# A hybrid layer joining RWKV recurrence and differential attention between projections

A Trainium2 kernel in raw Bass, and a series of changes to it. Each change is traced through the code, then its result is given.

The sync engine streams `w_in` in units into the four slots of `w_raw`; the scalar engine copies each unit into `w_hi`, the GPSIMD engine writes the remainder into `w_lo`, and the tensor engine multiplies `w_hi` with `hn_hi` and `hn_lo`, and `w_lo` with `hn_hi`, into PSUM. Iterations 0 to 16 follow `ITER`: while one head pair is projected, the pair projected before it goes through the RWKV or attention work, which the tensor, scalar and GPSIMD engines interleave with the unit loop, and the vector engine runs without one, through generators sorted by place. A last phase multiplies by `w_out`, moves four banks per pass into `proj_out`, normalises, adds `x` and stores. Engines are ordered by explicit semaphores: `arrived`, `hi_done`, `lo_done` and `unit_used` guard the weight ring, and `Steps` orders neighbouring instructions of one engine.

## The inputs

The reference program's inputs, by name, type and shape:

~~~text
x: float32 [1, 512, 2048]
meta_tokens: float32 [16, 2048]
pre_norm_w: float32 [1, 2048]
w_in: float32 [1, 2048, 8320]
rwkv_mu: float32 [1, 3200]
rwkv_w0: float32 [1, 1024]
rwkv_w_up: float32 [1, 64, 1024]
rwkv_a0: float32 [1, 1024]
rwkv_a_up: float32 [1, 64, 1024]
rwkv_k_k: float32 [1, 1024]
rwkv_k_a: float32 [1, 1024]
rwkv_r_k: float32 [1, 16, 64]
rwkv_gn_w: float32 [1, 1024]
rwkv_gn_b: float32 [1, 1024]
diff_lam_q1: float32 [1, 64]
diff_lam_k1: float32 [1, 64]
diff_lam_q2: float32 [1, 64]
diff_lam_k2: float32 [1, 64]
diff_subln_w: float32 [1, 128]
w_out: float32 [1, 2048, 2048]
post_norm_w: float32 [1, 2048]
~~~

## The kernel

This version passes the check below. Parts that the changes do not touch are left out, as marked.

~~~python
import math
import numpy as np
import concourse.bass as bass
from concourse import mybir
from contextlib import ExitStack
F32 = mybir.dt.float32
F32R = mybir.dt.float32r
F16 = mybir.dt.float16
ALU = mybir.AluOpType
ACT = mybir.ActivationFunctionType
AX = mybir.AxisListType.X
P = 128
D = 2048
SEQ = 512
META = 16
L = SEQ + META
KT = D // P
RW = 1024
NP_ = RW // P
HD = 64
CH = 64
PAD = CH - META
TP = PAD + L
NC = TP // CH
TG = 5
TPX = TG * P
GC = 3
NG = NC // GC
UK = 4
UPT = KT // UK
RING = 4
AHEAD = 3
LORA_COL = 3 * RW
G_COL = LORA_COL + P
ATT_COL = G_COL + RW
TILE_COLS = {"rwkv": (RW, 2 * RW, 0, G_COL),
             "attn": (ATT_COL, ATT_COL + RW, ATT_COL + 2 * RW, ATT_COL + 3 * RW)}
FULL = {"rwkv": (True, True, True, False), "attn": (False, True, True, False)}
N_TILES = 1 + 4 * 2 * NP_
SUB = 64
EDGE = 248
EPS, GN_EPS, SUB_EPS = 1e-6, 64e-5, 1e-5
LAM0 = 0.8 - 0.6 * math.exp(0.0)
C_DECAY = math.exp(-0.5)
NEG = -3.0e38
PC = {}
# ... lines 47 to 51 left out
N_PAR = _n
# ... lines 53 to 85 left out
LEVELS = 6
# ... lines 87 to 93 left out
def hybrid_layer(nc, x, meta_tokens, pre_norm_w, w_in, rwkv_mu, rwkv_w0, rwkv_w_up, rwkv_a0, rwkv_a_up,
                 rwkv_k_k, rwkv_k_a, rwkv_r_k, rwkv_gn_w, rwkv_gn_b, lam_q1, lam_k1, lam_q2, lam_k2,
                 subln_w, w_out, post_norm_w, c32_dram, c16_dram, rope_dram, out):
    ctx = ExitStack()
    with ctx:
        def sb(name, shape, dt=F32):
            return ctx.enter_context(nc.sbuf_tensor(name, shape, dt))
        def sem(name):
            return ctx.enter_context(nc.semaphore(name))
        hn_hi = sb("hn_hi", [P, KT, L], F32R)
        hn_lo = sb("hn_lo", [P, KT, L], F32R)
        w_raw = sb("w_raw", [P, RING, UK * P])
        w_hi = sb("w_hi", [P, RING, UK * P], F32R)
        w_lo = sb("w_lo", [P, RING, UK * P], F32R)
        big = sb("big", [P, 4 * D])
        c32 = sb("c32", [P, C32_W])
# ... lines 110 to 126 left out
        ARENA = 16180
        arena = sb("arena", [P, ARENA])
        taken = {}
        def carve(stage, name, n, dt=F32):
            at = taken.get(stage, 0)
            words = n if dt is F32 else n // 2
            taken[stage] = at + words
            assert taken[stage] <= ARENA, (stage, name, taken[stage])
            v = arena[:, at:at + words]
            return v if dt is F32 else v.bitcast(dt)
# ... lines 137 to 155 left out
        def two(name, n, dt=F32):
            return [carve("rwkv", f"{name}{b}", n, dt) for b in range(2)]
# ... lines 158 to 209 left out
        x_again = [carve("end", f"x_again{b}", D) for b in range(2)]
        sq_junk = carve("end", "sq_junk", SEQ)
        sq_sum = carve("end", "sq_sum", 16)
        sq_tot = carve("end", "sq_tot", 8)
        xin = big[:].rearrange("p (t d) -> p t d", t=4)
        ymix = big[:].rearrange("p (k t) -> p k t", k=KT)
        proj_out = xin
        def c32v(name):
            at, w = C32[name]
            return c32[:, at:at + w]
        def c16v(k):
            return c16[:, k * P:(k + 1) * P]
        ident, ident16, neg16 = c32v("ident"), c16v(0), c16v(1)
        level_masks = c16[:, 2 * P:].rearrange("p (l t) -> p l t", l=LEVELS)
        tiles = [ctx.enter_context(nc.psum_tensor(f"tile{b}", [P, 1024], F32)) for b in range(2)]
        ma = ctx.enter_context(nc.psum_tensor("ma", [P, 1024], F32))
        mb = ctx.enter_context(nc.psum_tensor("mb", [P, 1024], F32))
        S = {}
        def s(name):
            if name not in S:
                S[name] = sem(name)
            return S[name]
        arrived = [sem(f"arrived{b}") for b in range(RING)]
        block = ctx.enter_context(nc.Block())
        INV_STEPS = 18
        CHAIN_STEPS = 11
        def inv_at(g, step):
            return 14 + 12 * g + 12 * step / INV_STEPS
        def chain_at(g, step):
            return 26 + 12 * g + 12 * step / CHAIN_STEPS
        def attn_stage_at(gn):
            return 11 if gn else 1
        def attn_at(gn, qi):
            return (16 if gn else 6) + 14 * qi
        def column(table, at, i):
            return table[:, at + i:at + i + 1] if isinstance(i, int) else table[:, bass.ds(i + at, 1)]
        def out_banks(n):
            a, b = (tiles[0], tiles[1]) if n % 2 == 0 else (ma, mb)
            return [a[:, 0:512], a[:, 512:1024], b[:, 0:512], b[:, 512:1024]]
        def squares(act, n):
            for t in range(4):
                act.wait_ge(s("out_taken"), 4 * n + t + 1)
                if n + t:
                    act.wait_ge(s("out_sq"), 4 * n + t)
                nc.scalar.activation(sq_junk, proj_out[:, t, n * SEQ:(n + 1) * SEQ], ACT.Square,
                                     accum_out=sq_sum[:, 4 * t + n:4 * t + n + 1]).then_inc(s("out_sq"), 1)
        def upto(gens, place):
            while True:
                due = [g for g in gens if g[1] is not None and g[1] <= place]
                if not due:
                    return
                g = min(due, key=lambda g: g[1])
                g[1] = next(g[0], None)
        def begin(*gens):
            return [[g, next(g, None)] for g in gens]
        def unit_of(i, k):
            return i * 16 + (UPT + k)
        class Steps:
            def __init__(self, eng, name):
                self.eng, self.sm, self.n = eng, s(name), 0
            def __call__(self, ins):
                self.n += 1
                ins.then_inc(self.sm, 1)
                self.eng.wait_ge(self.sm, self.n)
            def quiet(self, ins):
                self.n += 1
                ins.then_inc(self.sm, 1)
            def clear(self):
                if self.n:
                    self.eng.wait_ge(self.sm, self.n)
                    self.eng.sem_clear(self.sm)
                self.n = 0
        ITER = ([(0, "rwkv", None, False), (1, "rwkv", "rwkv", False)], (2, 8, "rwkv", "rwkv", True),
                [(8, "attn", "rwkv", True), (9, "attn", "attn", True)], (10, 16, "attn", "attn", False),
                [(16, None, "attn", False)])
        def iterations(eng, body):
            for part in ITER:
                if isinstance(part, list):
                    for i, proj, work, gn in part:
                        body(i, proj, work, gn)
                else:
                    lo, hi, proj, work, gn = part
                    with eng.Fori(lo, hi) as i:
                        body(i, proj, work, gn)
        @block.sync
        def _(sp):
            sp.dma_start(par_rows[0:25, :], rwkv_mu[0].rearrange("(r c) -> r c", c=P)).then_inc(s("par_in"), 16)
            for name, src in (("a0", rwkv_a0[0]), ("k_k", rwkv_k_k[0]), ("k_a", rwkv_k_a[0]), ("gn_w", rwkv_gn_w[0]),
                              ("gn_b", rwkv_gn_b[0]), ("r_k", rwkv_r_k[0].rearrange("h d -> (h d)")),
                              ("pre", pre_norm_w[0]), ("sub", subln_w[0])):
                rows = src.shape[0] // P
                sp.dma_start(par_rows[PC[name]:PC[name] + rows, :],
                             src.rearrange("(r c) -> r c", c=P)).then_inc(s("par_in"), 16)
            xs = x[0].rearrange("(t p) d -> p t d", p=P)
            for t in range(4):
                sp.dma_start(xin[:, t, :], xs[:, t, :]).then_inc(s("x_in"), 16)
            sp.dma_start(xm[0:META, :], meta_tokens).then_inc(s("meta_in"), 16)
            sp.dma_start(c32[:], c32_dram).then_inc(s("const_in"), 16)
            sp.dma_start(c16[:], c16_dram).then_inc(s("const_in"), 16)
            for n, v in enumerate((lam_q1, lam_k1, lam_q2, lam_k2)):
                sp.dma_start(lam_in[:, n * HD:(n + 1) * HD],
                             v[0:1, :].broadcast_to([P, HD])).then_inc(s("lam_in"), 16)
            def load_unit(slot, col, rows0):
                src = w_in[0, rows0:rows0 + UK * P, col].rearrange("(k p) c -> p k c", p=P)
                sp.dma_start(w_raw[:, slot, :].rearrange("p (k c) -> p k c", k=UK),
                             src).then_inc(arrived[slot], 16)
            for h in range(UPT):
                load_unit(h, slice(LORA_COL, LORA_COL + P), h * UK * P)
            def body(i, proj, work, gn):
                if proj is None:
                    return
                first = 0 if proj == "rwkv" else NP_
                for k in range(16):
                    if k == 4 and isinstance(i, int) and i == 9:
                        sp.wait_ge(s("s_taken"), NP_ * NC)
                        sp.wait_ge(s("y_done"), NP_ * NG)
                        sp.dma_start(cos_t, rope_dram[:, 0:L]).then_inc(s("rope_in"), 16)
                        sp.dma_start(sin_t, rope_dram[:, L:2 * L]).then_inc(s("rope_in"), 16)
                    lora_next = k == 7 and proj == "rwkv"
                    q, h = divmod(k, UPT)
                    at = i * P + (TILE_COLS[proj][q] - first * P)
                    col = bass.ds(at if isinstance(i, int) else sp.snap(at), P)
                    sp.wait_ge(s("lo_done"), unit_of(i, k) - (RING - 1))
                    if lora_next and isinstance(i, int) and i == 0:
                        sp.wait_ge(s("zeroed"), 1)
                    elif lora_next:
                        sp.wait_ge(s("z_added"), i)
                        sp.wait_ge(s("a_done"), i)
                    load_unit(h, col, h * UK * P)
                    if lora_next:
                        c = slice(0, P) if isinstance(i, int) and i == 0 else bass.ds(i * P, P)
                        sp.dma_start(wu[0:HD, :], rwkv_w_up[0, :, c]).then_inc(s("lora_w_in"), 16)
                        sp.dma_start(au[HD:P, :], rwkv_a_up[0, :, c]).then_inc(s("lora_w_in"), 16)
                        sp.dma_start(w0b, rwkv_w0[0:1, c].broadcast_to([P, P])).then_inc(s("lora_w_in"), 16)
            iterations(sp, body)
            def out_units(n):
                for k in range(KT):
                    src = w_out[0, k * P:(k + 1) * P, bass.ds(n * SEQ, SEQ)]
                    sp.wait_ge(s("lo_done"), n * KT + (UPT * N_TILES + k - (RING - 1)))
                    sp.dma_start(w_raw[:, k % RING, :], src
                                 ).then_inc(arrived[k % RING], 16)
            out_units(0)
            sp.wait_ge(s("o_made"), NP_)
            sp.dma_start(post_b, post_norm_w[0:1, :].broadcast_to([P, D])).then_inc(s("post_in"), 16)
            for b in range(2):
                sp.dma_start(x_again[b], xs[:, b, :]).then_inc(s(f"x_back{b}"), 16)
            with sp.Fori(1, 4) as n:
                out_units(n)
            outs = out[0].rearrange("(t p) d -> p t d", p=P)
            for t in range(4):
                sp.wait_ge(s("out_made"), t + 1)
                sp.dma_start(outs[:, t, :], proj_out[:, t, :]).then_inc(s("out_stored"), 16)
                if t < 2:
                    sp.dma_start(x_again[t], xs[:, t + 2, :]).then_inc(s(f"x_back{t}"), 16)
            sp.wait_ge(s("out_stored"), 64)
        @block.tensor
        def _(pe):
            mm = nc.tensor.matmul
            def product(n, o, lhs, rhs, first=True, last=True):
                return mm(o, lhs, rhs, start=first, stop=last)
            pe.wait_ge(s("const_in"), 32)
            pe.wait_ge(s("par_in"), 16 * 9)
            nc.tensor.transpose(ma[:, 0:N_PAR], par_rows[0:N_PAR, :], ident[0:N_PAR, 0:N_PAR]
                                ).then_inc(s("par_turned"), 1)
            pe.wait_ge(s("par_made"), 1)
            for t in range(5):
                pe.wait_ge(s("x_normed"), t + 1)
            for k in range(KT):
                o = (ma, mb)[k % 2]
                if k >= 2:
# ... lines 380 to 391 left out
                last.then_inc(s("x_turned"), 1)
            def feature_tile(o, slot, h, kk_, full):
                kt = h * UK + kk_
                cols = slice(kk_ * P, (kk_ + 1) * P)
                parts = (((EDGE, 0, L // 2), (512, L // 2, L // 2)) if full else ((0, META, SEQ),))
                for w, t in ((w_hi, hn_hi), (w_hi, hn_lo), (w_lo, hn_hi)):
                    for at, tok, n in parts:
                        last = mm(o[:, at:at + n], w[:, slot, cols], t[:, kt, tok:tok + n],
                                  start=(kt == 0 and w is w_hi and t is hn_hi),
                                  stop=(kt == KT - 1 and w is w_lo))
                return last
            pe.wait_ge(s("hn_lo_made"), KT)
            for h in range(UPT):
                pe.wait_ge(s("lo_done"), h + 1)
                for c in range(UK):
                    last = feature_tile(tiles[0], h, h, c, True)
                last.then_inc(s("unit_used"), 1)
            def gn_pe(i, work):
                n = i - 1
# ... lines 411 to 428 left out
            def stage_pe(i, gn):
# ... lines 430 to 432 left out
                pe.wait_ge(s("lora_w_in"), n * 48)
                if not (isinstance(i, int) and i == 1):
                    pe.wait_ge(s("inv_taken"), (n - 1) * NG)
                    pe.wait_ge(s("s_taken"), (n - 1) * NC)
# ... lines 437 to 465 left out
            def inv_pe(i, g):
# ... lines 467 to 499 left out
                for l in range(1, LEVELS):
# ... lines 501 to 506 left out
                    for c in range(GC):
                        mm(ma[:, 512 + c * P:512 + (c + 1) * P], lv[:, (l * GC + c) * P:(l * GC + c + 1) * P],
                           bl(x16, c), start=True, stop=False)
                        last = mm(ma[:, 512 + c * P:512 + (c + 1) * P], ident16, ident16, start=False, stop=True)
                    last.then_inc(s("zz_done"), 1)
                    yield inv_at(g, 5 + 2 * l)
# ... lines 513 to 543 left out
            def chain_pe(i, g):
                b = g % 2
                n = i * NG + (g + 1 - NG)
                for c in range(GC):
# ... lines 548 to 561 left out
                    mm(o, apad[:, ch, :], state, start=True, stop=False)
                    mm(o, ak_t[b][:, c * P:(c + 1) * P], vb, start=False, stop=True).then_inc(s("g_done"), 1)
                    yo = mb[:, 512 + c * CH:512 + (c + 1) * CH]
                    if ch > 0:
# ... lines 566 to 579 left out
            def attn_stage_pe(i, gn):
# ... lines 581 to 594 left out
                yield at + 3
                pe.wait_ge(s("roped"), n * 2 - 1)
                for m in range(4):
                    nc.tensor.transpose(ma[:, m * P:(m + 1) * P], xr[:, m * P:(m + 1) * P], ident)
                nc.tensor.transpose(ma[0:META, 512:512 + P], xr[:, 512:L], ident).then_inc(s("vt_turned"), 1)
            def attn_pe(i, gn):
                n = i - NP_
                for qi in range(4):
# ... lines 603 to 606 left out
                    if qi == 0:
                        pe.wait_ge(s("roped"), n * 2)
                        pe.wait_ge(s("vt_taken"), n * 2)
                    else:
# ... lines 611 to 647 left out
                last.then_inc(s("o_turned"), 1)
            def body(i, proj, work, gn):
                gens = []
                if work == "rwkv":
                    gens = [stage_pe(i, gn)] + ([gn_pe(i, work)] if gn else [])
                    for g in range(NG):
                        gens += [chain_pe(i, g), inv_pe(i, g)]
                elif work == "attn":
                    gens = ([gn_pe(i, work)] if gn else []) + [attn_stage_pe(i, gn), attn_pe(i, gn)]
                gens = begin(*gens)
                for k in range(16):
                    q, h = divmod(k, UPT)
                    if proj is not None:
                        u = unit_of(i, k)
                        g = i * 4 + (q + 1)
                        if h == 0 and not (isinstance(i, int) and i == 0 and q == 0):
                            pe.wait_ge(s("tile_freed"), g - 1)
                        pe.wait_ge(s("lo_done"), u + 1)
                    for c in range(UK):
                        if proj is not None:
                            last = feature_tile(tiles[(q + 1) % 2], h, h, c, FULL[proj][q])
                            if c == UK - 1:
                                last.then_inc(s("unit_used"), 1)
                        upto(gens, k * UK + c)
                upto(gens, 1000)
            iterations(pe, body)
            pe.wait_ge(s("y_lo"), KT)
            pe.wait_ge(s("tile_freed"), N_TILES)
            pe.wait_ge(s("o_made"), NP_)
            for n in range(4):
                banks = out_banks(n)
                if n >= 2:
                    pe.wait_ge(s("out_taken"), 4 * (n - 1))
                for k in range(KT):
                    pe.wait_ge(s("lo_done"), UPT * N_TILES + n * KT + k + 1)
                    for t in range(4):
                        y = slice(t * P, (t + 1) * P)
                        mm(banks[t], hn_hi[:, k, y], w_hi[:, k % RING, :], start=(k == 0), stop=False)
                        mm(banks[t], hn_hi[:, k, y], w_lo[:, k % RING, :], start=False, stop=False)
                        last = mm(banks[t], hn_lo[:, k, y], w_hi[:, k % RING, :], start=False, stop=(k == KT - 1))
                    last.then_inc(s("unit_used"), 1)
        @block.scalar
        def _(act):
            A = nc.scalar.activation
            steps = Steps(act, "act_step")
            def split_hi(u, slot, turn):
                act.wait_ge(arrived[slot], turn * 16)
                if not (isinstance(u, int) and u < RING):
                    act.wait_ge(s("unit_used"), u - (RING - 1))
                nc.scalar.copy(w_hi[:, slot, :], w_raw[:, slot, :]).then_inc(s("hi_done"), 1)
            for t in range(5):
                act.wait_ge(s("x_in" if t < 4 else "meta_in"), 64 if t < 4 else 16)
# ... lines 700 to 702 left out
                rows = P if t < 4 else META
                A(junk[0:rows, :], v, ACT.Square, accum_out=norm_s[0:rows, t:t + 1]).then_inc(s("norm_sq"), 1)
            for t in range(5):
                v = xin[:, t, :] if t < 4 else xm[0:META, :]
# ... lines 707 to 720 left out
            for u in range(UPT, UPT + AHEAD):
                split_hi(u, u % RING, 2)
            act.wait_ge(s("unit_used"), UPT)
            act.wait_ge(s("zeroed"), 1)
            A(lora[:, PAD:TP], tiles[0][:, EDGE:EDGE + L], ACT.Copy, scale=om_mu[:, 24:25]).then_inc(s("lora_base"), 1)
            act.wait_ge(s("tile_freed"), 1)
            A(lora[0:HD, PAD:TP], lora[0:HD, PAD:TP], ACT.Tanh).then_inc(s("lora_made"), 1)
            def tile_act(i, proj, work):
                if proj == "rwkv":
                    for q, (xt, mu) in enumerate(((xk, 8), (xv, 16), (xr, 0))):
                        yield 16 * q + 15.5
                        act.wait_ge(s("unit_used"), i * 16 + (8 + 4 * q))
                        if work == "rwkv":
                            act.wait_ge(s("bonus_taken"), i)
# ... lines 735 to 737 left out
                yield 63.5
                act.wait_ge(s("unit_used"), i * 16 + 20)
                A(tanh_g[:], tiles[0][:, 0:SEQ], ACT.Tanh, scale=0.5).then_inc(s("gate_tanh"), 1)
            def gn_act(i):
                n = i - 1
                yield 3.5
                act.wait_ge(s("centre_done"), n)
                act.wait_ge(s("tile_freed"), i * 4 + 1)
                A(t512, mb[:, 0:SEQ], ACT.Copy).then_inc(s("centre_taken"), 1)
                A(t512b, mb[:, 0:SEQ], ACT.Square).then_inc(s("centre_taken"), 1)
                yield 7
                act.wait_ge(s("gn_powed"), n)
                A(t512b.rearrange("p (m d) -> p m d", d=HD), gn_pow.unsqueeze(2).broadcast_to([P, 8, HD]),
                  ACT.Copy).then_inc(s("gn_spread"), 1)
            def stage_act(i, gn):
# ... lines 753 to 765 left out
                act.wait_ge(s("tile_freed"), i * 4 - 2)
                A(tmp[:, 0:TP], xk[:], ACT.Square, scale=column(par, PC["k_k"], i - 1)).then_inc(s("sq_made"), 1)
                yield 8
                act.wait_ge(s("kk_powed"), n)
# ... lines 770 to 781 left out
            def inv_act(i, g):
                b = g % 2
                n = i * NG + (g + 1 - NG)
                W = GC * P
# ... lines 786 to 823 left out
            def attn_act(i, gn):
# ... lines 825 to 836 left out
                for qi in range(4):
# ... lines 838 to 852 left out
                    act.wait_ge(s("o_taken"), c)
                    A(o_sq[:, qi * P:(qi + 1) * P], o_sb[:, qi * P:(qi + 1) * P], ACT.Square).then_inc(s("o_squared"), 1)
                at = attn_at(gn, 3)
                yield at + 13
# ... lines 857 to 859 left out
            def split_y_act():
                act.wait_ge(s("unit_used"), UPT * N_TILES)
                for k in range(KT):
                    yield 4 * k + 2 if k < KT - 1 else 200
                    act.wait_ge(s("y_made" if k < NP_ else "o_made"), k % NP_ + 1)
                    A(hn_hi[:, k, 0:SEQ], ymix[:, k, :], ACT.Copy).then_inc(s("y_hi"), 1)
            def body(i, proj, work, gn):
                gens = []
                if work == "rwkv":
                    gens = [stage_act(i, gn)] + ([gn_act(i)] if gn else [])
                    for g in range(NG):
                        gens += [chain_act(i, g), inv_act(i, g)]
                elif work == "attn":
                    gens = ([gn_act(i)] if gn else []) + [attn_act(i, gn)]
                if proj is not None:
                    gens.append(tile_act(i, proj, work))
                else:
                    gens.append(split_y_act())
                gens = begin(*gens)
                for k in range(16):
                    if proj is not None:
                        split_hi(unit_of(i, k + AHEAD), (k + AHEAD) % RING, i * 4 + (2 + (k + AHEAD) // UPT))
                    upto(gens, k * UK + 3)
                upto(gens, 1000)
                steps.clear()
# ... lines 885 to 894 left out
        def _(pool):
            T = nc.gpsimd.tensor_tensor
            def split_lo(u, slot):
                pool.wait_ge(s("hi_done"), u + 1)
                T(w_lo[:, slot, :], w_raw[:, slot, :], w_hi[:, slot, :].bitcast(F32),
                  ALU.subtract).then_inc(s("lo_done"), 1)
            nc.gpsimd.memset(power[:], -0.5).then_inc(s("power_made"), 1)
            pool.wait_ge(s("power_made"), 1)
# ... lines 903 to 909 left out
            def powed(done, out_, in_, w, name, n):
                pool.wait_ge(s(done), n)
                T(out_[:, 0:w], in_[:, 0:w], power[:, 0:w], ALU.pow).then_inc(s(name), 1)
            def stage_pool(i):
                yield 7.5
                powed("n2_taken", kk_pow, kk_small, 2 * TG, "kk_powed", i)
            def gn_pool(i):
                yield 6
                powed("var_taken", gn_pow, gn_small, 8, "gn_powed", i - 1)
            def attn_pool(i, gn):
                yield attn_at(gn, 3) + 12.7
                powed("ovar_taken", at_pow, at_var, 4, "o_powed", i - NP_)
            def body(i, proj, work, gn):
                gens = []
                if work == "rwkv":
                    gens.append(stage_pool(i))
                if gn:
                    gens.append(gn_pool(i))
                if work == "attn":
                    gens.append(attn_pool(i, gn))
                gens = begin(*gens)
                for k in range(16):
                    if proj is not None:
                        split_lo(unit_of(i, k + AHEAD), (k + AHEAD) % RING)
                    upto(gens, k * UK + 3)
                upto(gens, 1000)
# ... lines 936 to 941 left out
        def _(dve):
            V = nc.vector
            steps = Steps(dve, "dve_step")
            TT, STT, TS = V.tensor_tensor, V.scalar_tensor_tensor, V.tensor_scalar
# ... lines 946 to 969 left out
            V.memset(lora[:, TP:TPX], 0.0)
            for k in range(KT):
                dve.wait_ge(s("hn_hi_made"), k + 1)
                o = (ma, mb)[k % 2]
# ... lines 974 to 982 left out
            STT(lora[:, PAD + 1:TP], tiles[0][:, EDGE:EDGE + L - 1], par[:, PC["mu_l"]:PC["mu_l"] + 1],
                lora[:, PAD + 1:TP], ALU.mult, ALU.add).then_inc(s("tile_freed"), 1)
            def tile_dve(i, proj, work):
                for q in range(3):
                    yield 16 * q + 15.6
                    o = tiles[(q + 1) % 2]
                    xt = (xk, xv, xr)[q]
                    if proj == "rwkv":
                        dve.wait_ge(s("x_based"), i * 3 + (q + 1))
                        STT(xt[:, PAD + 1:TP], o[:, EDGE:EDGE + L - 1], column(par, (8, 16, 0)[q], i),
                            xt[:, PAD + 1:TP], ALU.mult, ALU.add).then_inc(s("tile_freed"), 1)
                    else:
                        dve.wait_ge(s("unit_used"), i * 16 + (8 + 4 * q))
                        if work == "rwkv":
                            dve.wait_ge(s("vpad_made"), 2 * NP_)
                        else:
                            dve.wait_ge(s("vt_turned"), i - NP_)
                        full = FULL[proj][q]
                        n, at = (L, EDGE) if full else (SEQ, 0)
                        V.tensor_copy(xt[:, 0:n], o[:, at:at + n]).then_inc(s("tile_freed"), 1)
# ... lines 1003 to 1005 left out
            def gn_dve(i):
                n = i - 1
                yield 5.5
                dve.wait_ge(s("var_done"), n)
                TS(gn_small, mb[:, 512:520], GN_EPS, None, ALU.add).then_inc(s("var_taken"), 1)
                yield 9.2
                dve.wait_ge(s("gn_turned"), n)
                steps(TT(t512, t512, mb[:, 512:1024], ALU.mult))
                steps(TS(t512, t512, column(par, PC["gn_w"], i - 2), column(par, PC["gn_b"], i - 2),
                         ALU.mult, ALU.add))
                steps(TT(t512, t512, bonus_v, ALU.add))
                dst = ymix[:, i - 2, :] if isinstance(i, int) else ymix[:, bass.ds(i - 2, 1), :].rearrange(
                    "p a t -> p (a t)")
                dve.wait_ge(s("gate_moved"), n)
                STT(dst, gate2[:], 0.5, t512, ALU.mult, ALU.mult).then_inc(s("y_made"), 1)
            def stage_dve(i):
                n = i
                yield 1
                dve.wait_ge(s("z_done"), n)
                dve.wait_ge(s("lora_w_in"), n * 48)
                TT(zt.rearrange("p (g c) -> p g c", g=TG), ma[:, 0:TPX].rearrange("p (g c) -> p g c", g=TG),
                   w0b.unsqueeze(1).broadcast_to([P, TG, P]), ALU.add).then_inc(s("z_added"), 1)
                yield 2
                dve.wait_ge(s("z_tanh"), n)
                TS(zt, zt, 1.0, -0.5 * C_DECAY, ALU.add, ALU.mult).then_inc(s("z_made"), 1)
                yield 7
                dve.wait_ge(s("n2_done"), n)
                TS(kk_small, ma[:, 0:2 * TG], 1e-24, None, ALU.max).then_inc(s("n2_taken"), 1)
                yield 10
                dve.wait_ge(s("kk_turned"), n)
                steps(STT(kk, xk[:], column(par, PC["k_k"], i - 1), ma[:, 0:TP], ALU.mult, ALU.mult))
                dve.wait_ge(s("e_made"), n * 2)
                e0, e1 = ew3[:, :, 0:CH], ew3[:, :, 1:CH + 1]
                c3 = lambda v: v[:, 0:TP].rearrange("p (c t) -> p c t", c=NC)
                dve.wait_ge(s("a_made"), n)
                steps.quiet(STT(tmp[:, 0:TP], tha, 1.0, kk, ALU.add, ALU.mult))
                for h in range(2):
                    r = slice(h * HD, (h + 1) * HD)
                    STT(apad[r, :, h * CH:(h + 1) * CH], c3(kk)[r], -1.0, e0[r], ALU.mult, ALU.mult)
                steps(TS(kp, tha, column(half_ka, 0, i - 1), column(om_ka, 0, i - 1), ALU.mult, ALU.add))
                steps(TT(kp, kp, xk[:], ALU.mult))
                STT(kk[:, 0:SEQ], xr[:, CH:TP], column(par, PC["r_k"], i - 1), kp[:, CH:TP], ALU.mult,
                    ALU.mult).then_inc(s("stage_r_made"), 1)
                for h in range(2):
                    r = slice(h * HD, (h + 1) * HD)
                    STT(bpad[r, :, h * CH:(h + 1) * CH], c3(tmp)[r], 0.5, c3(emi)[r], ALU.mult, ALU.mult)
                    TT(kpad[r, :, h * CH:(h + 1) * CH], c3(kp)[r], c3(emi)[r], ALU.mult)
                TT(c3(rc), c3(xr), e1, ALU.mult).then_inc(s("pads_made"), 1)
                yield 13
                dve.wait_ge(s("bonus_done"), n)
                TT(bonus_v, mb[:, 0:SEQ], xv[:, CH:TP], ALU.mult).then_inc(s("bonus_taken"), 1)
                V.memset(state, 0.0).then_inc(s("state_zeroed"), 1)
            def inv_dve(i, g):
                b = g % 2
                n = i * NG + (g + 1 - NG)
                W = GC * P
# ... lines 1062 to 1101 left out
                    V.tensor_copy(u_sb, mb[:, 0:P]).then_inc(s("u_taken"), 1)
                    yield chain_at(g, 2.8 + 3 * c)
                    dve.wait_ge(s("s_done"), m)
                    dve.wait_ge(s("s_scaled"), m)
                    STT(state, mb[:, 0:P], ew3[:, ch, CH:CH + 1], state0, ALU.mult, ALU.add).then_inc(s("s_taken"), 1)
            def attn_dve(i, gn):
                n = i - NP_
                at = attn_stage_at(gn)
                yield at - 0.5
                if gn:
                    dve.wait_ge(s("s_taken"), NP_ * NC)
                    dve.wait_ge(s("y_taken"), NP_ * NG)
                    V.memset(qpad[0][HD:P, :], 0.0)
                    V.memset(qpad[1][0:HD, :], 0.0)
                    dve.wait_ge(s("rope_in"), 32)
                yield at + 0.5
                if not gn:
                    dve.wait_ge(s("roped"), n * 2 - 2)
                steps.quiet(TT(rt1[:, 0:SEQ], xk[:, 0:SEQ], cos_t[:, META:L], ALU.mult))
                dve.wait_ge(s("rotq_done"), n)
                steps(TT(rt2[:, 0:SEQ], ma[:, 0:SEQ], sin_t[:, META:L], ALU.mult))
                TT(qpad[0][0:HD, :], rt1[0:HD, 0:SEQ], rt2[0:HD, 0:SEQ], ALU.add)
                TT(qpad[1][HD:P, :], rt1[HD:P, 0:SEQ], rt2[HD:P, 0:SEQ], ALU.add).then_inc(s("roped"), 1)
                yield at + 1.5
                dve.wait_ge(s("roped"), n * 2 - 1)
                steps.quiet(TT(rt1, xv[:, 0:L], cos_t, ALU.mult))
                dve.wait_ge(s("rotk_done"), n)
                steps(TT(rt2, mb[:, EDGE:EDGE + L], sin_t, ALU.mult))
                TT(kr, rt1, rt2, ALU.add).then_inc(s("roped"), 1)
                for qi in range(4):
                    base = attn_at(gn, qi)
                    c = n * 4 + (qi - 3)
                    at = EDGE if qi == 3 else 0
                    width = META + (qi + 1) * P
                    for m, o in ((0, ma), (1, mb)):
                        yield base + 1 + m
                        dve.wait_ge(s("score_done"), c * 2 + (m - 1))
                        d = o[:, at + width - P:at + width]
                        steps(TT(d, d, c32v("causal"), ALU.add))
                        steps(V.reduce_max(at_max[:, m:m + 1], o[:, at:at + width], AX))
                        TS(at_neg[:, m:m + 1], at_max[:, m:m + 1], -HD ** -0.5, None,
                           ALU.mult).then_inc(s("neg_made"), 1)
                    yield base + 5
                    dve.wait_ge(s("exp_made"), c * 2)
                    steps(V.reciprocal(at_inv, at_sum))
                    steps(TT(at_inv[:, 1:2], at_inv[:, 1:2], lam[:], ALU.mult))
                    steps(TS(prob[1][:, 0:width], prob[1][:, 0:width], at_inv[:, 1:2], None, ALU.mult))
                    STT(prob[0][:, 0:width], prob[0][:, 0:width], at_inv[:, 0:1], prob[1][:, 0:width], ALU.mult,
                        ALU.subtract).then_inc(s("combined"), 1)
                    yield base + 11
                    dve.wait_ge(s("pv_done"), c)
                    V.tensor_copy(o_sb[:, qi * P:(qi + 1) * P], mb[:, 0:P]).then_inc(s("o_taken"), 1)
                at = attn_at(gn, 3)
                yield at + 12.5
                dve.wait_ge(s("ovar_done"), n)
                TS(at_var, mb[:, 512:516], SUB_EPS, None, ALU.add).then_inc(s("ovar_taken"), 1)
                yield at + 14.5
                dve.wait_ge(s("o_turned"), n)
                steps(TT(o_sb, o_sb, ma[:, 0:SEQ], ALU.mult))
                dve.wait_ge(s("gate_moved"), i)
                dst = ymix[:, i - 1, :] if isinstance(i, int) else ymix[:, bass.ds(i - 1, 1), :].rearrange(
                    "p a t -> p (a t)")
                STT(dst, gate2[:], gate_sub[:], o_sb, ALU.mult, ALU.mult).then_inc(s("o_made"), 1)
            def split_y_dve():
                for k in range(KT):
                    yield 4 * k + 2.2 if k < KT - 1 else 200
                    dve.wait_ge(s("y_hi"), k + 1)
                    TT(hn_lo[:, k, 0:SEQ], ymix[:, k, :], hn_hi[:, k, 0:SEQ].bitcast(F32),
                       ALU.subtract).then_inc(s("y_lo"), 1)
            def body(i, proj, work, gn):
                gens = []
                if work == "rwkv":
                    gens = [stage_dve(i)] + ([gn_dve(i)] if gn else [])
                    for g in range(NG):
                        gens += [chain_dve(i, g), inv_dve(i, g)]
                elif work == "attn":
                    gens = ([gn_dve(i)] if gn else []) + [attn_dve(i, gn)]
                gens.append(tile_dve(i, proj, work) if proj is not None else split_y_dve())
                upto(begin(*gens), 1000)
                steps.clear()
            steps.clear()
            iterations(dve, body)
            for n in range(4):
                dve.wait_ge(s("unit_used"), UPT * N_TILES + KT * (n + 1))
                for t in range(4):
                    V.tensor_copy(proj_out[:, t, n * SEQ:(n + 1) * SEQ], out_banks(n)[t]).then_inc(s("out_taken"), 1)
            for t in range(4):
                dve.wait_ge(s("out_sq"), 16)
                steps(V.reduce_sum(sq_tot[:, t:t + 1], sq_sum[:, 4 * t:4 * t + 4], AX))
                TS(sq_tot[:, t:t + 1], sq_tot[:, t:t + 1], 1.0 / D, EPS, ALU.mult, ALU.add).then_inc(s("tot_made"), 1)
            dve.wait_ge(s("post_in"), 16)
            for t in range(4):
                dve.wait_ge(s("tot_powed"), t + 1)
                dve.wait_ge(s(f"x_back{t % 2}"), 16 * (t // 2 + 1))
                steps(STT(proj_out[:, t, :], proj_out[:, t, :], sq_tot[:, 4 + t:5 + t], post_b, ALU.mult, ALU.mult))
                TT(proj_out[:, t, :], proj_out[:, t, :], x_again[t % 2], ALU.add).then_inc(s("out_made"), 1)
INPUTS = ("x", "meta_tokens", "pre_norm_w", "w_in", "rwkv_mu", "rwkv_w0", "rwkv_w_up", "rwkv_a0", "rwkv_a_up",
          "rwkv_k_k", "rwkv_k_a", "rwkv_r_k", "rwkv_gn_w", "rwkv_gn_b", "diff_lam_q1", "diff_lam_k1",
          "diff_lam_q2", "diff_lam_k2", "diff_subln_w", "w_out", "post_norm_w")
def kernel(**inputs):
    import concourse.bacc as bacc
    from concourse.bass_utils import run_bass_kernel_spmd
    nc = bacc.Bacc("TRN2", target_bir_lowering=False, num_devices=1)
    arrays, args = {}, []
    tables = dict(zip(("table_f32", "table_f16", "table_rope"), constants()))
    for name, a in [(n, inputs[n]) for n in INPUTS] + list(tables.items()):
        a = np.ascontiguousarray(a)
        arrays[name] = a
        args.append(nc.dram_tensor(name, a.shape, mybir.dt.from_np(a.dtype), kind="ExternalInput").ap())
    out = nc.dram_tensor("out", (1, SEQ, D), F32, kind="ExternalOutput").ap()
# ... lines 1212 to 1215 left out
~~~

## The check

Each version is built for the chip and then run in the instruction-level simulator with its race detector on. The run must end, and the outputs must be finite and agree with the reference within bounds. A version can fail by a data race (a PSUM bank conflict among them), a semaphore race, a deadlock, NaN or inf, wrong values, a read of memory that it has not written, or a refusal by the build. The simulator fills memory that was never written with NaN and refuses most reads of bytes that still belong to an earlier tile.

## Change 1, to the kernel above

~~~diff
--- before.py
+++ after.py
@@ -1123,7 +1123,6 @@
                 TT(qpad[0][0:HD, :], rt1[0:HD, 0:SEQ], rt2[0:HD, 0:SEQ], ALU.add)
                 TT(qpad[1][HD:P, :], rt1[HD:P, 0:SEQ], rt2[HD:P, 0:SEQ], ALU.add).then_inc(s("roped"), 1)
                 yield at + 1.5
-                dve.wait_ge(s("roped"), n * 2 - 1)
                 steps.quiet(TT(rt1, xv[:, 0:L], cos_t, ALU.mult))
                 dve.wait_ge(s("rotk_done"), n)
                 steps(TT(rt2, mb[:, EDGE:EDGE + L], sin_t, ALU.mult))
@@ -1169,6 +1168,7 @@
                     TT(hn_lo[:, k, 0:SEQ], ymix[:, k, :], hn_hi[:, k, 0:SEQ].bitcast(F32),
                        ALU.subtract).then_inc(s("y_lo"), 1)
             def body(i, proj, work, gn):
+                steps.clear()
                 gens = []
                 if work == "rwkv":
                     gens = [stage_dve(i)] + ([gn_dve(i)] if gn else [])
~~~

The change drops the wait on `roped` before `rt1` is rewritten from `xv` in `attn_dve`, and adds a `steps.clear()` at the top of the vector engine's `body`. Two things are to be checked: whether `rt1` is rewritten only after both `qpad` additions have finished with it, and whether `dve_step` agrees with the count in `steps` when each `body` begins.

In `attn_dve`, `steps(TT(rt2[:, 0:SEQ], ma[:, 0:SEQ], sin_t[:, META:L], ALU.mult))` waits for its own `dve_step` increment. Two additions follow: one reads `rt1[0:HD, 0:SEQ]` and carries no increment, the other reads `rt1[HD:P, 0:SEQ]` and raises `roped`. The next vector instruction, `steps.quiet(TT(rt1, xv[:, 0:L], cos_t, ALU.mult))`, writes 528 columns of `rt1` on all 128 partitions. The newest count awaited before it is `dve_step`, 5 at i = 9 (three steps of `gn_dve`, two here), and that precedes both additions. No semaphore orders the write of `rt1` behind the first addition's read. By the hold rule of the Trainium skill's VectorE page, start quadrants 0, 2, 0 make the second addition and the rewrite each start after all earlier ones finished, so by that model a chip would not be harmed; the detector's demand for a semaphore is broken.

`clear` acts only `if self.n:`. One call precedes `iterations(dve, body)` and one ends each `body`, so the count is 0 at entry and the new call emits nothing. The unguarded `rt1` write decides.

Verdict: it fails with a data race.

Result: the version failed with a data race.

~~~text
RaceCondition: Single-core race (core 0)
WRITE(arena) without proper synchronization with prior op READ(arena) which is DVE instruction #960, but this WRITE is only synchronized with DVE instructions through #959.
Prior Instruction I-8490 : DVE TensorTensor wait:S[dve_step]>=5 out=[dt.float32@arena_set+3120:[[16180, 64], [1, 512]]] in=[dt.float32@arena_set+5312:[[16180, 64], [1, 512]], dt.float32@arena_set+5840:[[16180, 64], [1, 512]]] op=AluOpType.add 
Current Instruction I-8492 : DVE TensorTensor out=[dt.float32@arena_set+5312:[[16180, 128], [1, 528]]] in=[dt.float32@xv_set:[[576, 128], [1, 528]], dt.float32@arena_set+2064:[[16180, 128], [1, 528]]] op=AluOpType.mult  update:S[dve_step]++1
~~~

## Change 2, to the kernel above

~~~diff
--- before.py
+++ after.py
@@ -309,12 +309,14 @@
             for n, v in enumerate((lam_q1, lam_k1, lam_q2, lam_k2)):
                 sp.dma_start(lam_in[:, n * HD:(n + 1) * HD],
                              v[0:1, :].broadcast_to([P, HD])).then_inc(s("lam_in"), 16)
-            def load_unit(slot, col, rows0):
+            def load_unit(u, slot, col, rows0, wait=True):
+                if wait:
+                    sp.wait_ge(s("lo_done"), u - (RING - 1))
                 src = w_in[0, rows0:rows0 + UK * P, col].rearrange("(k p) c -> p k c", p=P)
                 sp.dma_start(w_raw[:, slot, :].rearrange("p (k c) -> p k c", k=UK),
                              src).then_inc(arrived[slot], 16)
             for h in range(UPT):
-                load_unit(h, slice(LORA_COL, LORA_COL + P), h * UK * P)
+                load_unit(h, h, slice(LORA_COL, LORA_COL + P), h * UK * P, wait=False)
             def body(i, proj, work, gn):
                 if proj is None:
                     return
@@ -325,7 +327,7 @@
                         sp.wait_ge(s("y_done"), NP_ * NG)
                         sp.dma_start(cos_t, rope_dram[:, 0:L]).then_inc(s("rope_in"), 16)
                         sp.dma_start(sin_t, rope_dram[:, L:2 * L]).then_inc(s("rope_in"), 16)
-                    lora_next = k == 7 and proj == "rwkv"
+                    lora_next = k == 8 and proj == "rwkv"
                     q, h = divmod(k, UPT)
                     at = i * P + (TILE_COLS[proj][q] - first * P)
                     col = bass.ds(at if isinstance(i, int) else sp.snap(at), P)
@@ -335,7 +337,7 @@
                     elif lora_next:
                         sp.wait_ge(s("z_added"), i)
                         sp.wait_ge(s("a_done"), i)
-                    load_unit(h, col, h * UK * P)
+                    load_unit(unit_of(i, k), h, col, h * UK * P)
                     if lora_next:
                         c = slice(0, P) if isinstance(i, int) and i == 0 else bass.ds(i * P, P)
                         sp.dma_start(wu[0:HD, :], rwkv_w_up[0, :, c]).then_inc(s("lora_w_in"), 16)
@@ -344,9 +346,8 @@
             iterations(sp, body)
             def out_units(n):
                 for k in range(KT):
-                    src = w_out[0, k * P:(k + 1) * P, bass.ds(n * SEQ, SEQ)]
                     sp.wait_ge(s("lo_done"), n * KT + (UPT * N_TILES + k - (RING - 1)))
-                    sp.dma_start(w_raw[:, k % RING, :], src
+                    sp.dma_start(w_raw[:, k % RING, :], w_out[0, k * P:(k + 1) * P, bass.ds(n * SEQ, SEQ)]
                                  ).then_inc(arrived[k % RING], 16)
             out_units(0)
             sp.wait_ge(s("o_made"), NP_)
~~~

The change puts a wait on `lo_done` inside `load_unit`, keeps the one in `body`, moves `lora_next` from `k == 7` to `k == 8`, and inlines `src` in `out_units`. Two things are to be checked: whether `load_unit` is given the unit number that matches each reused slot of `w_raw`, and whether `wu`, `au` and `w0b` are reloaded after their last readers and before `stage_pe` needs them.

`unit_of(i, k)` is `i * 16 + (UPT + k)` with `UPT` 4, so u = 16i + 4 + k, and the slot h = k mod 4 equals u mod 4. The slot's previous unit is u - 4. `split_lo` adds one to `lo_done` per unit, so threshold u - 3 covers units 0 to u - 4; `split_lo` of u - 4 itself waits for `hi_done` >= u - 3, so `split_hi` has read the slot too. The four preamble loads fill unused slots with `wait=False`. The wait kept in `body` repeats the threshold.

At `k == 8` the waits on `z_added` and `a_done` keep threshold i (`zeroed` at i = 0) and still precede the three DMAs; `z_added` is raised by the addition that reads `w0b`. Sync now reaches them with one more unit loaded, so the other engines can only get further. The DMAs add 48 and are issued before units k = 9 to 15, which the tensor engine needs to leave iteration i. `stage_pe` of i + 1 then waits for 48(i + 1), so it meets loaded tables.

Verdict: it passes the check.

Result: the version passed the check.

## Change 3, to the kernel above

~~~diff
--- before.py
+++ after.py
@@ -247,11 +247,11 @@
             a, b = (tiles[0], tiles[1]) if n % 2 == 0 else (ma, mb)
             return [a[:, 0:512], a[:, 512:1024], b[:, 0:512], b[:, 512:1024]]
         def squares(act, n):
+            act.wait_ge(s("unit_used"), UPT * N_TILES + KT * (n + 1))
             for t in range(4):
-                act.wait_ge(s("out_taken"), 4 * n + t + 1)
                 if n + t:
                     act.wait_ge(s("out_sq"), 4 * n + t)
-                nc.scalar.activation(sq_junk, proj_out[:, t, n * SEQ:(n + 1) * SEQ], ACT.Square,
+                nc.scalar.activation(sq_junk, out_banks(n)[t], ACT.Square,
                                      accum_out=sq_sum[:, 4 * t + n:4 * t + n + 1]).then_inc(s("out_sq"), 1)
         def upto(gens, place):
             while True:
~~~

The change makes `squares` read the PSUM banks from `out_banks(n)` after a wait on `unit_used`, instead of reading `proj_out` after waits on `out_taken`. Two things are to be checked: whether the scalar and vector engines are kept from accessing one bank at the same time, and whether the tensor engine rewrites a bank only after `squares` has finished reading it.

For n = 0, `out_banks(n)` gives the two banks of `tiles[0]` and then the two of `tiles[1]`. The vector engine waits for `unit_used` >= `UPT * N_TILES + KT * (n + 1)`, which is 260 + 16 = 276, and copies bank t = 0 first. `squares` now waits for the same 276; at n = t = 0 the `out_sq` wait is skipped, and its first activation reads the same bank on the same 128 partitions. No wait stands between the `tensor_copy` and the activation. The Trainium skill's PSUM page makes two engines on one bank and quadrant at once an error, reads against reads included, with colliding reads returning wrong data.

For the rewrite at n = 2, the tensor engine waits for `out_taken` >= 4 * (2 - 1) = 4. That counts vector copies of pass 0, so this wait by itself does not cover the new scalar reads of those banks. The rewrite comes two passes later. The two engines meet on the first bank of `tiles[0]` already in pass 0.

Verdict: it fails with a data race.

Result: the version failed with a data race.

~~~text
PsumBankConflict: PSUM bank conflict (core 0): Activation READ(tile0) and the earlier DVE READ(tile0) both use PSUM bank 0, partitions 0-31, and nothing orders them: the earlier instruction is DVE instruction #1434 and engine Activation is only synchronized with DVE instructions through #1433. Two engines may not access one 2048-byte PSUM bank within the same 32-partition quadrant at the same time, reads included and whether or not their bytes overlap (here partitions 0-127 on DVE and 0-127 on Activation): the bank is one single-ported RAM per partition and the hardware does not arbitrate. On trn2 the NEFF runs to completion and NRT reports TRAINIUM_NC_ERROR_TYPE_PSUM_COLLISION (NRT_EXEC_COMPLETED_WITH_ERR, code 1004), a colliding read can return corrupted data and a colliding Activation or DVE write is mostly dropped; measured for every pairing of a PE write, an Activation read or write and a DVE read or write in one block, clean across quadrants and across banks. Order the two with a semaphore wait, or put them on different banks. (neuron-cc's scheduler fences such pairs, in a pass concourse does not run; Tile serializes the accesses to each PSUM bank.)
[cut]
~~~

## Change 4, on top of change 2

~~~diff
--- before.py
+++ after.py
@@ -331,7 +331,6 @@
                     q, h = divmod(k, UPT)
                     at = i * P + (TILE_COLS[proj][q] - first * P)
                     col = bass.ds(at if isinstance(i, int) else sp.snap(at), P)
-                    sp.wait_ge(s("lo_done"), unit_of(i, k) - (RING - 1))
                     if lora_next and isinstance(i, int) and i == 0:
                         sp.wait_ge(s("zeroed"), 1)
                     elif lora_next:
~~~

The change removes the wait on `lo_done` from the sync engine's `body`, leaving the one inside `load_unit`. Two things are to be checked: whether every load into `w_raw` from `body` still follows the `split_lo` that last read its slot, and whether the sync engine can wait on `z_added` and `a_done` ahead of `lo_done` without blocking work that those semaphores depend on.

Every load from `body` is `load_unit(unit_of(i, k), h, col, h * UK * P)` with `wait` left True, so `sp.wait_ge(s("lo_done"), u - (RING - 1))` stands ahead of its `dma_start`. With u = 16i + 4 + k, the slot last held unit u - 4, and `lo_done` >= u - 3 means `split_lo` has finished that unit. `split_lo` itself waited for `hi_done` >= u - 3, so `split_hi` had read it as well. The removed wait had the same threshold, so each DMA keeps its guard.

At `k == 8`, u is 16i + 12 and the thresholds are i for `z_added`, i for `a_done` (at i = 0, 1 for `zeroed` instead) and 16i + 9 for `lo_done`. Sync issues no DMA between these waits, so the load leaves when all three counts are reached, whichever is tested first. In the version it starts from, that load also left only after all three. Units through 16i + 11 are already issued, and `stage_dve` of iteration i needs `lora_w_in` at 48i, filled by DMAs issued in iteration i - 1. Nothing that raises `z_added` or `a_done` is held back by the new order.

Verdict: it passes the check.

Result: the version passed the check.

## Change 5, to the kernel above

~~~diff
--- before.py
+++ after.py
@@ -329,7 +329,6 @@
                     q, h = divmod(k, UPT)
                     at = i * P + (TILE_COLS[proj][q] - first * P)
                     col = bass.ds(at if isinstance(i, int) else sp.snap(at), P)
-                    sp.wait_ge(s("lo_done"), unit_of(i, k) - (RING - 1))
                     if lora_next and isinstance(i, int) and i == 0:
                         sp.wait_ge(s("zeroed"), 1)
                     elif lora_next:
~~~

The change removes the wait on `lo_done` that the sync engine's `body` makes before each `load_unit`. Two things are to be checked: whether each `arrived[slot]` count that `split_hi` waits for still stands for one fully landed unit, and whether a slot of `w_raw` is overwritten only after `split_hi` and `split_lo` have read its previous unit.

The preamble issues units 0 to 3 into slots 0 to 3, each adding 16 to `arrived[slot]`. `body` at i = 0, k = 0 then calls `load_unit` for slot 0 again, for unit 4. The removed line held this load until `lo_done` >= 4 - 3 = 1, and that count implies `hi_done` >= 1 and `arrived[0]` >= 16. Now the first wait sync meets in `body` is `zeroed`, at k = 7, so unit 4 is issued directly behind unit 3, and unit 0 may still be in flight. The Trainium skill's DMA page says a later DMA may finish writing before an earlier one on the same engine and queue. Two writes to `w_raw[:, 0, :]` are thus unordered, and 16 in `arrived[0]` can be made up of completions from both, so it no longer stands for one landed unit.

On overwriting, `split_hi` of unit 0 reads slot 0 only after `arrived[0]` reaches 16, and `split_lo` reads it after that. Sync waits for neither, so unit 4 can replace unit 0 before both reads. This second fault comes later, because the two writes can overlap before any read is released.

Verdict: it fails with a data race.

Result: the version failed with a data race.

~~~text
RaceCondition: Single-core race (core 0)
WRITE(w_raw) without proper synchronization with prior op WRITE(w_raw) that updates arrived0 to 16, but this WRITE only waited on arrived0 >= 0. Both are SDMA packets (numbered per (queue, engine) ring, over the whole run, in the order their producers registered them): prior is packets on HWDGE queue of SP (qSPDynamicHW) engines 0,1,2,3,4,5,6,7,8,9,10,11,12,13,14,15 (#20 on engine 0); current is packets on HWDGE queue of SP (qSPDynamicHW) engines 0,1,2,3,4,5,6,7,8,9,10,11,12,13,14,15 (#24 on engine 0): same ring (engine 0), but no packet from #20 up to (not including) #24 carries DMB or WB, an [cut]
[cut]
~~~
